# A change to a kernel

A Trainium2 kernel in raw Bass. Each change is traced through the code before it is run; then its result is given, and at the end why.

## The inputs

From the reference program:

~~~python
D_MODEL = 1024
BATCH = 1
SEQ = 256
DEPTH = 1
PLE_DIM = 256
D_POOL = 512
POOL_WINDOWS = (2, 4, 8, 16)
N_POOL_GROUPS = len(POOL_WINDOWS)
POOL_GROUP = D_POOL // N_POOL_GROUPS
D_ATTN = D_MODEL - D_POOL
N_HEADS = 8
HEAD_DIM = D_ATTN // N_HEADS
MOBA_BLOCK = 256
MOBA_TOPK = 3
Q_CHUNK = 32
NUM_BUCKETS = 32
MAX_DISTANCE = 128
D_FF = 2816
CONV_WIDTH = 3
EPS = 1e-6
D_IN = D_POOL + 3 * D_ATTN
DEPTH_2 = 2
CONV_WIDTH_2 = 512
CONV_K = 3
SWA_HEADS = 8
SWA_KV_HEADS = 2
SWA_HEAD_DIM = 64
WINDOW = 128
SWA_BLOCK = 128
GLA_HEADS = 4
GLA_DK = 64
GLA_DV = 128
GLA_GATE_RANK = 16
GLA_GATE_TAU = 16.0
GLA_CHUNK = 64
MLA_HEADS = 4
MLA_Q_RANK = 256
MLA_KV_RANK = 128
MLA_NOPE = 64
MLA_ROPE = 32
MLA_V = 128
MLA_BLOCK = 128
ROPE_THETA = 10000.0
D_FF_2 = ((-(-8 * D_MODEL // 3) + 255) // 256) * 256
ALPHA = (2.0 * DEPTH_2) ** 0.25
BETA = (8.0 * DEPTH_2) ** -0.25
LN_EPS = 1e-5
RMS_EPS = 1e-6
N_EVEN = (DEPTH_2 + 1) // 2
N_ODD = DEPTH_2 // 2
EVEN_IN = sum(EVEN_SPLITS)
def setup_inputs(seed=0):
    out = dict(first_inputs(seed))
    for name, value in second_inputs(seed + 1).items():
        if name != "x":
            out[name + "_2"] = value
    return out
def setup_inputs(seed=0):
    import zlib
    import numpy as np
    out = dict(_drawn_inputs(seed))
    spreads = {}
    factors = {'conv_b': 3.52,
     'ev_sinks_2': 8.0,
     'od_gla_w_gate_2': 3.902,
     'od_gla_b_gate_2': 8.0,
     'od_gla_norm_g_2': 8.0,
     'od_mla_q_norm_g_2': 8.0,
     'od_mla_kv_norm_g_2': 8.0}
    for name, (base, spread) in spreads.items():
        noise = np.random.default_rng([zlib.crc32(name.encode()), seed]).standard_normal(out[name].shape)
        drawn = base * np.exp(spread * noise) if base else spread * noise
        out[name] = __import__('jax').numpy.asarray(drawn.astype(out[name].dtype))
    for name, factor in factors.items():
        out[name] = (out[name] * factor).astype(out[name].dtype)
    return out
~~~

## The kernel

This version passes the check below. Parts that the changes do not touch are left out, as marked.

~~~python
from contextlib import ExitStack
import math
import numpy as np
import concourse.bass as bass
from concourse import mybir
F32 = mybir.dt.float32
F32R = mybir.dt.float32r
U8 = mybir.dt.uint8
ALU = mybir.AluOpType
ACT = mybir.ActivationFunctionType
AX_X = mybir.AxisListType.X
P = 128
SEQ = 256
D = 1024
NCH = D // P
PLE = 256
HEADS, DH = 8, 64
# ... lines 18 to 21 left out
BUCKETS, MAX_DISTANCE = 32, 128
# ... lines 23 to 26 left out
SLOTS = 6
# ... lines 28 to 48 left out
VEC, _at = {}, 0
# ... lines 50 to 53 left out
    VEC[_name] = _at
# ... lines 55 to 57 left out
class Cursor:
    def __init__(self):
        self.n, self.turn, self.per = 0, None, 0
    def at(self, more=0):
# ... lines 62 to 68 left out
class Chain:
    def __init__(self, eng, sem):
        self.eng, self.sem, self.count = eng, sem, Cursor()
    def done(self, ins):
        self.count.n += 1
        return ins.then_inc(self.sem, 1)
    def settle(self):
        self.eng.wait_ge(self.sem, self.count.at())
def build(nc, d, out):
    with ExitStack() as ctx:
        def sb(name, shape, dt=F32):
            return ctx.enter_context(nc.sbuf_tensor(name, shape, dt))
# ... lines 81 to 86 left out
        op_hi_wide = sb("op_hi", [P, NCH, SEQ + 2], F32R)
        op_lo_wide = sb("op_lo", [P, NCH, SEQ + 2], F32R)
        op_hi, op_lo = op_hi_wide[:, :, 0:SEQ], op_lo_wide[:, :, 0:SEQ]
        mix_hi = sb("mix_hi", [P, NCH, SEQ], F32R)
        mix_lo = sb("mix_lo", [P, NCH, SEQ], F32R)
        y = sb("y", [P, NCH, SEQ])
        sq = sb("sq", [P, NCH, SEQ])
        proj = sb("proj", [P, 16, SEQ])
        vtok = sb("vtok", [P, 2, 512])
        rinv = sb("rinv", [P, 512])
        tok_var = sb("tok_var", [P, 8])
        tok_rinv = sb("tok_rinv", [P, 8])
        tok_ffn = sb("tok_ffn", [P, 2])
        first = sb("first", [P, 1])
        minus_half = sb("minus_half", [P, 8])
        bias = sb("bias", [P, HEADS, 384])
# ... lines 103 to 115 stand in the diff
        rel = sb("rel", [BUCKETS + 1, HEADS])
        invc = sb("invc", [P, 4, 16])
        masks = sb("masks", [P, 2, 384])
        rope = sb("rope", [P, SEQ])
        gmask = sb("gmask", [P, len(LEVELS), P], U8)
        scan0 = sb("scan0", [P, SEQ])
        pt = sb("pt", [P, 2, SEQ])
# ... lines 123 to 134 stand in the diff
        flat = work[:, :, :].rearrange("p a b -> p (a b)")
        att = flat[:, 0:1024].rearrange("p (a b) -> p a b", a=2)
        gb, gd, ge = flat[:, 1024:1536], flat[:, 1536:2048], flat[:, 2048:2560]
        gdd = proj[:, 12:16, :].rearrange("p (a c) t -> p a (c t)", a=2)
# ... lines 139 to 141 left out
        cross = flat[:, 3584:4096].rearrange("p (a b) -> p a b", a=2)
        wide = bias[:, :, :].rearrange("p a b -> p (a b)")
# ... lines 144 to 153 stand in the diff
            p_hi_done p_split sig_done gate_z gate_zb softplus_done decay_ready decay_exp decayed
            level_done level_kept cross_kept gla_out gla_sq gla_copied
            mla_sq mla_normed rinv_ready mla_hi mla_split rope_done mla_evac
            shift_hi x_scaled x_own x_summed x_mean x_mean_copied x_centred vop_hi vop_lo gr_done
            act_step dve_step result_ready acc_done pool_step gate_summed rinv_copied out_stored""".split()
        S = {n: sem(n) for n in names}
        raw_loaded = [sem(f"raw_loaded_{s}") for s in range(SLOTS)]
        EV_IN, EV_EVEN, EV_ODD = 0, 14, 14 + 19
# ... lines 162 to 165 left out
        def bank(b, a=0, n=512):
            return ps[:, b, a:a + n]
        def chunk(b, c):
            return ps[:, b, c * SEQ:c * SEQ + SEQ]
# ... lines 170 to 175 left out
        def vcol(name, c, n=1):
            at = VEC[name] + c
            return vec[:, at:at + n]
        def fp(ap):
            return ap.bitcast(F32)
        def over(ap, n):
            return ap.unsqueeze(1).to_broadcast([ap.shape[0], n, ap.shape[1]])
# ... lines 183 to 190 left out
        def _(sp):
            sp.dma_start(vec[:], d["vec"]).then_inc(S["vec_loaded"], 16)
# ... lines 193 to 199 left out
            with sp.Fori(1, rounds) as r:
                at = [sp.snap(r * SLOTS + s) for s in range(SLOTS)]
                for s in range(SLOTS):
                    sp.wait_ge(S["split_done"], r * SLOTS + (s - SLOTS + 1))
                    sp.dma_start(raw[:, s, :], d["stream"][bass.ds(at[s], 1)].rearrange("a p n -> p (a n)")
                                 ).then_inc(raw_loaded[s], 16)
            for v in range(rounds * SLOTS, UNITS):
                sp.wait_ge(S["split_done"], v - SLOTS + 1)
                sp.dma_start(raw[:, v % SLOTS, :], d["stream"][v]).then_inc(raw_loaded[v % SLOTS], 16)
            for i in range(4):
# ... lines 210 to 216 stand in the diff
        def _(pool):
            own = Chain(pool, S["x_own"])
            def chained(ins):
                own.done(ins)
                own.settle()
# ... lines 222 to 234 left out
            pool.memset(mean_w[:, 0, :], 1.0 / D).then_inc(S["pool_const"], 1)
            pool.memset(mean_w[:, 1, :], 1.0 / 256).then_inc(S["pool_const"], 1)
            pool.memset(mean_w[:, 2, :], 1.0 / 128).then_inc(S["pool_const"], 1)
            pool.memset(minus_half[:], -0.5).then_inc(S["pool_const"], 1)
            pool.memset(pad_b[:, :, 0:16], 0.0).then_inc(S["pool_const"], 1)
            pool.memset(pad_c[:, :, 0:16], 0.0).then_inc(S["pool_const"], 1)
            pool.memset(u_pad[:, :, 0:16], 0.0).then_inc(S["pool_const"], 1)
            inverse_root(0)
# ... lines 243 to 250 stand in the diff
                chained(pool.tensor_tensor(x_sum[:], x[:, 0:4, :], x[:, 4:8, :], ALU.add))
                chained(pool.tensor_tensor(x_sum[:, 0:2, :], x_sum[:, 0:2, :], x_sum[:, 2:4, :], ALU.add))
                pool.tensor_tensor(x_sum[:, 0, :], x_sum[:, 0, :], x_sum[:, 1, :], ALU.add).then_inc(S["x_summed"], 1)
            def centre_x(n):
                pool.wait_ge(S["x_mean_copied"], n)
# ... lines 256 to 318 left out
        def _(pe):
            unit, sq_count, hidden, head_count = Cursor(), Cursor(), Cursor(), Cursor()
# ... lines 321 to 356 left out
            def in_chunk(xh, xl, first, last, by_bank=True, half=None):
                s = take()
                for c in range(NCH) if half is None else range(4 * half, 4 * half + 4):
                    w = slice(c * P, c * P + P)
                    m = three(acc(c), w_hi[:, s, w], w_lo[:, s, w], xh, xl, first and c % 2 == 0, last,
                              skip_group_check=True)
                    if last and by_bank and c in (1, 3, 5):
                        m.then_inc(S["acc_done"], 1)
                if half != 0:
                    given(m)
            def token_unit(n, xh, xl, k0, kn, last, s=None, col=0, banks=(4, 5)):
                s = take()
                for k in range(kn):
                    w = slice(k * n, k * n + n)
                    for t in range(2):
                        tok = slice(t * P, t * P + P)
                        o = bank(banks[t], 0, n)
                        a, b = xh[:, k0 + k, tok], xl[:, k0 + k, tok]
                        pe.matmul(o, a, w_hi[:, s, w], start=k0 + k == 0, stop=False)
                        pe.matmul(o, a, w_lo[:, s, w], start=False, stop=False)
                        m = pe.matmul(o, b, w_hi[:, s, w], start=False, stop=last and k == kn - 1)
                given(m)
# ... lines 379 to 391 left out
            def square_mean(b):
                def src(c):
# ... lines 394 to 410 left out
            def feed_forward(operand, free, scaled, shifted=True):
                hi, lo, n = (op_hi_wide, op_lo_wide, SEQ + 2) if shifted else (op_hi, op_lo, SEQ)
# ... lines 413 to 450 left out
            def attention(n, q, k, v, o, fillers, mixed, between={}):
                h0 = head_count.n
                fillers = [[c if isinstance(c, tuple) else (c, None) for c in f] for f in fillers]
                order = [c for f in fillers for c, _ in f]
                def filler(c, half):
                    pe.wait_ge(S["mix_ready"], mixed(c))
# ... lines 457 to 472 left out
                def values(h):
                    g = h0 + h
                    lo, free = o(h)
                    pe.wait_ge(S["probT_copied"], g + 1)
                    if free is not None:
                        pe.wait_ge(S["mix_ready"], free)
                    pe.matmul(ps[lo:lo + v(h, 0).shape[1], 7, 0:SEQ], v(h, 0), probT[:, g % 2, 0:SEQ],
                              start=True, stop=False, skip_group_check=True)
                    pe.matmul(ps[lo:lo + v(h, 0).shape[1], 7, P:SEQ], v(h, 1), probT[:, g % 2, SEQ:384],
                              start=False, stop=True, skip_group_check=True).then_inc(S["heads_done"], 1)
                for t in range(n + 2):
# ... lines 484 to 490 left out
                    for f in fillers[t][:1] if t == n else fillers[t]:
                        filler(*f)
                    if 1 <= t <= n:
                        turn(t - 1)
# ... lines 495 to 508 stand in the diff
                if c == 0:
                    first_chunks(chunk(0, 0), chunk(1, 0), 0)
                elif c > 1:
                    out_chunk(chunk(c % 4, 0))
                if c == 0:
                    pe.wait_ge(S["pool_const"], 4)
                    square_mean(6)
                    pe.wait_ge(S["consts_loaded"], 16 * len(consts))
                    pe.matmul(ps[0:HEADS, 7, 0:384], rel[:], strip, start=True, stop=True
# ... lines 518 to 541 stand in the diff
            pe.wait_ge(S["acc_free"], 2)
            pe.wait_ge(S["p_split"], 1)
            for c in range(2):
                in_chunk(p_hi[:, c, :], p_lo[:, c, :], c == 0, c == 1, by_bank=False)
            for c in range(NCH):
                if c >= 4:
                    pe.wait_ge(S["sig_done"], c - 3)
                if c == 0:
# ... lines 550 to 556 stand in the diff
                    first_chunks(chunk(0, 0), chunk(1, 0), 3)
                elif c > 1:
# ... lines 559 to 574 stand in the diff
                if i:
                    pe.wait_ge(S["decayed"], i)
# ... lines 577 to 579 left out
                for a in range(2):
                    for t in range(2):
                        at = a * SEQ + t * P
# ... lines 583 to 591 left out
            for c in range(12):
                if c >= 4:
                    pe.wait_ge(S["evac"], EV_ODD + c - 3)
# ... lines 595 to 605 left out
                if c == 4:
                    pe.wait_ge(S["evac"], EV_ODD + 1)
# ... lines 608 to 612 left out
            pe.wait_ge(S["evac"], EV_ODD + 12)
# ... lines 614 to 672 left out
            attention(
# ... lines 674 to 677 left out
                fillers=[[], [], [], [(4, 0)], [(4, 1), (5, 0)], [(5, 1), 6, 7, 0, 1, 2, 3]],
                mixed=lambda c: 17 + c - 4 if c >= 4 else 22 if c < 2 else 24,
# ... lines 680 to 687 left out
        def _(act):
            own = Chain(act, S["act_step"])
            unit, split, head_count, hidden = (Cursor() for _ in range(4))
            def split_hi():
# ... lines 692 to 695 left out
                if centred(split.n):
                    own.done(act.activation(w_hi[:, s, :], raw[:, s, :], ACT.Copy, scale=-1.0 / D,
                                            accum_out=row_mean[:, s:s + 1]))
# ... lines 699 to 704 left out
            def step(ahead=True):
                if ahead:
                    split_hi()
                unit.n += 1
            def unit_done():
                act.wait_ge(S["units_done"], unit.at())
# ... lines 711 to 732 left out
            def normed_operand(gain, shift, layer):
                accs[0] += 3
                act.wait_ge(S["units_done"], unit.at(-2))
                act.activation(op_hi_wide[:, :, SEQ:], vcol(shift, layer * 8, 8).unsqueeze(2).to_broadcast([P, NCH, 2]),
                               ACT.Copy).then_inc(S["shift_hi"], 1)
# ... lines 738 to 746 left out
            def copy_mean(n):
                act.wait_ge(S["x_mean"], n)
                act.activation(x_mean_sb, chunk(6, 0), ACT.Copy).then_inc(S["x_mean_copied"], 1)
            def copy_out(dst, src, func=ACT.Copy, scale=1.0):
                act.activation(dst, src, func, scale=scale).then_inc(S["evac"], 1)
            def probs(g, sink=None):
                r = g % 2
                act.wait_ge(S["shift_ready"], g + 1)
                act.activation(logit[:, r, 0:P], logit[:, r, 0:P], ACT.Exp, bias=stat[:, r, 0:1],
                               accum_out=stat[:, r, 2:3])
                if sink is not None:
                    act.activation(stat[:, r, 6:8], stat[:, r, 0:2], ACT.Exp, bias=vcol("sinks", sink))
                act.activation(logit[:, r, P:384], logit[:, r, P:384], ACT.Exp, bias=stat[:, r, 1:2],
                               accum_out=stat[:, r, 3:4]).then_inc(S["probs_done"], 1)
            def attention(n, fillers, sink=None, between={}):
                h0 = head_count.n
                for t in range(n + 2):
                    if t >= 2:
                        g = h0 + t - 2
                        act.wait_ge(S["probT_done"], g + 1)
                        if g >= 2:
                            act.wait_ge(S["heads_done"], g - 1)
                        act.activation(probT[:, g % 2, :], bank(6, 0, 384), ACT.Copy).then_inc(S["probT_copied"], 1)
                    for _ in range(fillers[t]):
                        step()
                    if t < n:
                        probs(h0 + t, sink and sink(t))
# ... lines 774 to 779 stand in the diff
                    for part in range(2):
                        step(ahead=not skip[0])
# ... lines 782 to 817 left out
            for name, ap in consts:
                act.dma_start(ap, d[name]).then_inc(S["consts_loaded"], 16)
            act.wait_ge(S["pool_const"], 1)
            own.done(act.activation(first[:], mean_w[:, 0, 0:1], ACT.Copy))
            act.wait_ge(S["vec_loaded"], 16)
# ... lines 823 to 833 left out
            for c in range(12):
                step()
# ... lines 836 to 850 stand in the diff
            operand_hi(x, "x_ready", gain="g_ffn_pre")
            act.wait_ge(S["late_loaded"], 16 * len(late_consts))
            act.activation(p_hi, pt[:], ACT.Copy).then_inc(S["p_hi_done"], 1)
# ... lines 854 to 860 left out
            for c in range(NCH):
                step()
# ... lines 863 to 879 stand in the diff
            def decay(i):
                act.wait_ge(S["decay_ready"], i)
# ... lines 882 to 885 left out
            for c in range(12):
                step()
                if c == 2:
                    for i in range(4):
                        act.wait_ge(S["x_scaled"], i + 1)
                        for k in (2 * i, 2 * i + 1):
                            own.done(act.activation(x[:, k, :], sq[:, k, :], ACT.Identity, bias=vcol("ln_ffn_b", k),
                                                    scale=vcol("ln_ffn_g", k)))
                    own.settle()
                    for i in range(4):
                        act.activation(pair(mix_hi, i), pair(x, i), ACT.Copy).then_inc(S["vop_hi"], 1)
                if 4 <= c < 8:
                    act.wait_ge(S["evac"], EV_ODD + c + 1)
                    act.activation(proj[:, 4 + c, :], proj[:, 4 + c, :], ACT.Silu, bias=shift_col[:, c - 4:c - 3]
                                   ).then_inc(S["gr_done"], 1)
                if c == 6:
# ... lines 902 to 906 left out
                    act.activation(ge, ge, ACT.Ln, bias=1.0).then_inc(S["softplus_done"], 1)
                if c == 8:
                    act.wait_ge(S["evac"], EV_ODD + 4)
                    own.done(act.activation(sq[:, 4:6, :], proj[:, 0:2, :], ACT.Square))
                    act.activation(sq[:, 6, :], proj[:, 3, :], ACT.Square).then_inc(S["mla_sq"], 1)
                if c == 9:
                    decay(1)
            for i in range(2, 6):
                step()
                decay(i)
                if i == 4:
                    act.wait_ge(S["mla_normed"], 1)
                    act.activation(op_hi[:, 4:7, :], y[:, 0:3, :], ACT.Copy).then_inc(S["mla_hi"], 1)
# ... lines 920 to 958 left out
        def _(dve):
            own = Chain(dve, S["dve_step"])
            unit, split, stats, hidden, head_count, ln = (Cursor() for _ in range(6))
# ... lines 962 to 972 left out
            def step(ahead=True):
                if ahead:
                    split_lo()
                unit.n += 1
            def unit_done():
                dve.wait_ge(S["units_done"], unit.at())
            def chained(ins):
                own.done(ins)
                own.settle()
# ... lines 982 to 1084 left out
            def put_mix(c, n, src, hi_scale=None):
                hi, lo = mix_hi[:, c:c + n, :], mix_lo[:, c:c + n, :]
                chained(dve.tensor_copy(hi, src))
                dve.tensor_tensor(lo, src, fp(hi), ALU.subtract).then_inc(S["mix_ready"], n)
# ... lines 1089 to 1101 left out
                    m = dve.tensor_scalar(stat[:, r, 0:2], stat[:, r, 0:2], vcol("sinks", sink), -1.0, ALU.max, ALU.mult)
# ... lines 1103 to 1112 left out
            def attention(n, tile, scale, fillers, per_chunk, sink=None, between={}):
                h0 = head_count.n
                for t in range(n + 2):
                    if 1 <= t <= n:
                        normalise(h0 + t - 1, sink and sink(t - 1))
                    if t < n:
                        logits(h0 + t, tile(t), scale, sink and sink(t))
                    if t >= 2 and (t - 1) % per_chunk == 0:
                        dve.wait_ge(S["heads_done"], h0 + t - 1)
                        put_mix(4 + (t - 1) // per_chunk - 1, 1, ps[:, 7:8, 0:SEQ])
                    if t in between:
                        between[t]()
# ... lines 1125 to 1130 stand in the diff
                dve.tensor_copy(rinv[:, 0:SEQ], chunk(b, 1)).then_inc(S["rinv_copied"], 1)
                dve.wait_ge(S["rinv_copied"], rinvs[0])
# ... lines 1133 to 1139 left out
            def split_p():
                dve.wait_ge(S["p_hi_done"], 1)
                dve.tensor_tensor(p_lo, pt[:], fp(p_hi), ALU.subtract).then_inc(S["p_split"], 1)
            def feed_forward(convolve, late=0):
# ... lines 1144 to 1148 left out
                def hidden_chunk(c, j):
# ... lines 1150 to 1152 left out
                    for part in range(2):
# ... lines 1154 to 1156 left out
                        if part == 0:
                            unit_done()
                            g = gate_n[:, c, :]
                            if convolve:
# ... lines 1161 to 1165 left out
                                dve.scalar_tensor_tensor(conv[:, c, 2:], g[:, 0:SEQ - 2], wcol(0, j), conv[:, c, 2:],
                                                         ALU.mult, ALU.add).then_inc(S["conv_done"], 1)
# ... lines 1168 to 1223 left out
            for c in range(16):
                step()
                if c == 0:
                    hand_statistic(6, RMS_EPS)
                    dve.wait_ge(S["table_ready"], 1)
                    dve.tensor_copy(table, ps[0:HEADS, 7, 0:384].rearrange("h (a b) -> h a b", a=2)
# ... lines 1230 to 1236 stand in the diff
                if c == 5:
                    dve.wait_ge(S["evac"], EV_IN + 4)
                    n = 16 + SEQ
                    chained(dve.tensor_tensor(pad_b[:, :, 1:n], u_pad[:, :, 1:n], u_pad[:, :, 0:n - 1], ALU.add))
# ... lines 1241 to 1244 left out
                if c == 7:
                    sums = [pad_b, pad_c, pad_b, pad_c]
                    for g in range(4):
                        own.done(dve.scalar_tensor_tensor(proj[:, g, :], sums[g][:, g, 16:], 0.5 ** (g + 1),
                                                          u_pad[:, g, 16:], ALU.mult, ALU.subtract))
                    own.settle()
                    for g in range(4):
                        own.done(dve.tensor_tensor(proj[:, g, 0:16], sums[g][:, g, 16:32], invc[:, g, :], ALU.mult))
# ... lines 1253 to 1266 stand in the diff
            step()
            step()
# ... lines 1269 to 1277 left out
            for c in range(18):
                step()
                if c == 13:
                    dve.wait_ge(S["evac"], EV_EVEN + 12)
                    z = proj[:, 4:8, :]
                    chained(dve.tensor_tensor(z, z, proj[:, 8:12, :], ALU.mult))
                if c == 14:
                    for tap in (2, 1, 0):
                        for g in range(4):
# ... lines 1287 to 1289 left out
                            else:
                                a = 2 - tap
                                m = dve.scalar_tensor_tensor(sq[:, g, a:], z[:, g, 0:SEQ - a], w, sq[:, g, a:],
                                                             ALU.mult, ALU.add)
                            own.done(m)
                        own.settle()
                if c == 15:
# ... lines 1297 to 1304 stand in the diff
            def decayed(i, m):
                dve.wait_ge(S["decay_exp"], i)
# ... lines 1307 to 1312 left out
                kl, _ = halves(proj[:, 6:8, :].rearrange("p a t -> p (a t)"), m)
                own.done(dve.tensor_tensor(ol, el, kl, ALU.mult))
                queries = proj[:, 4:6, :].rearrange("p a t -> p (a t)")
                for h in range(2):
# ... lines 1317 to 1324 left out
                    last = dve.tensor_tensor(dst, er, qr, ALU.mult)
# ... lines 1326 to 1354 left out
                    dve.tensor_scalar(dst, dst, bank(c, SEQ, 1), None, ALU.add).then_inc(S["evac"], 1)
                elif c < 8:
                    own.done(dve.tensor_tensor(dst, chunk(c % 4, 0), rinv[:, 0:SEQ], ALU.mult))
                    dve.tensor_copy(shift_col[:, c - 4:c - 3], bank(c % 4, SEQ, 1)).then_inc(S["evac"], 1)
# ... lines 1359 to 1410 left out
            turned = sq[lo_q, 4:8, :]
# ... lines 1412 to 1458 left out
def stream_of(i):
# ... lines 1460 to 1472 left out
    turned = lambda t: np.concatenate([t[:, 16:], t[:, :16]], 1)
# ... lines 1474 to 1495 left out
def constants():
# ... lines 1497 to 1499 left out
    half = BUCKETS // 2
    large = half + (np.log(nf / np.float32(half)) / np.float32(math.log(MAX_DISTANCE / half)) * half).astype(np.int32)
    bucket = np.where(n < half, n, np.minimum(large, BUCKETS - 1))
    strip = np.zeros((BUCKETS + 1, 384), np.float32)
    strip[bucket, np.arange(384)] = dist >= 0
    strip[BUCKETS] = np.where(dist >= 0, 0.0, NEG)
# ... lines 1506 to 1509 left out
    invc = np.stack([1.0 / np.minimum(np.arange(16) + 1, 2 ** (g + 1)) for g in range(4)])
# ... lines 1511 to 1513 left out
    ang = np.arange(SEQ, dtype=np.float32)[None, :] * inv.astype(np.float32)[:, None]
    cos, sin = np.cos(ang), np.sin(ang)
# ... lines 1516 to 1522 stand in the diff
def features(v):
    return np.ascontiguousarray(v.T.reshape(-1, P, SEQ).transpose(1, 0, 2))
# ... lines 1525 to 1546 left out
~~~

## The check

Each version is built for the chip and then run in the instruction-level simulator with its race detector on. The run must end, and the outputs must be finite and agree with the reference within bounds. A version can fail by a data race, a semaphore race, a deadlock, NaN or inf, wrong values, a read of memory that it has not written, or a refusal by the build. The simulator fills memory that was never written with NaN and refuses most reads of bytes that still belong to an earlier tile.

## Change 1, to the kernel above

~~~diff
--- before.py
+++ after.py
@@ -103,13 +103,13 @@
         logit = sb("logit", [P, 2, 384])
         probT = sb("probT", [P, 2, 384])
         stat = sb("stat", [P, 2, 8])
+        pair_stat = sb("pair_stat", [P, 2, 16])
         work = sb("work", [P, 17, SEQ])
         row_mean = sb("row_mean", [P, SLOTS])
         shift_col = sb("shift_col", [P, 4])
         x_sum = sb("x_sum", [P, 4, SEQ])
         vec = sb("vec", [P, N_VEC])
         ident = sb("ident", [P, P])
-        flip = sb("flip", [P, P])
         mean_w = sb("mean_w", [P, 3, P])
         wpool = sb("wpool", [P, 4, P])
         w_gate = sb("w_gate", [16, 256])
@@ -123,12 +123,13 @@
         ps = ctx.enter_context(nc.psum_tensor("ps", [P, 8, 512], F32))
         scratch = nc.dram_tensor("bias_rows", (HEADS, 384), F32, kind="Internal")
         gmask_f = proj[:, 12:16, :].rearrange("p a b -> p (a b)").rearrange("p (l k) -> p l k", l=len(LEVELS))
-        skew = y
         strip = work[0:BUCKETS + 1, 15:17, 0:192]
         table = work[0:HEADS, 13:15, 0:192]
         pads = work[:, 0:13, :].rearrange("p a b -> p (a b)")[:, 0:12 * (16 + SEQ)] \
             .rearrange("p (k c t) -> p k c t", k=3, c=4)
         u_pad, pad_b, pad_c = pads[:, 0], pads[:, 1], pads[:, 2]
+        pair_logit, pair_probT = (work[:, i:i + 6, :].rearrange("p a b -> p (a b)").rearrange("p (g e k) -> p g e k", g=2, e=2)
+                                  for i in (0, 6))
         h_hi, h_lo = mix_hi[:, 0:2, :], mix_lo[:, 0:2, :]
         p_hi, p_lo = mix_hi[:, 2:4, :], mix_lo[:, 2:4, :]
         h_fp, gate, conv, gate_n = (proj[:, i:i + 2, :] for i in (0, 2, 4, 6))
@@ -144,10 +145,10 @@
         mq = wide[:, 0:1024].rearrange("p (h t) -> p h t", h=4)
         mk = wide[:, 1024:2048].rearrange("p (h t) -> p h t", h=4)
         mv = wide[:, 2048:3072].rearrange("p (t n) -> p t n", t=2)
-        swa_k = y[:, 0, :]
+        swa_k, swa_v = y[:, 0, :], y[:, 1, :]
         gla_o = proj[:, 12:16, :].rearrange("p (a c) t -> p a (c t)", a=2)
-        names = """vec_loaded consts_loaded late_loaded pool_const table_ready table_copied table_stored skew_loaded
-            flip_done bias_copied split_hi_done split_done units_done sq_ready sq_summed mean_done
+        names = """vec_loaded consts_loaded late_loaded pool_const table_ready table_copied table_stored bias_loaded
+            pair_scored pair_read pair_shift pair_exp pair_scaled pair_turned pair_copied pair_summed v_turned split_hi_done split_done units_done sq_ready sq_summed mean_done
             stat_done var_ready tok_rinv_ready spread_done x_ready norm_hi operand_ready acc_free z_ready centred evac
             pooled pool_mixed mix_ready scores_done logits_done shift_ready probs_done probs_scaled
             probT_done probT_copied heads_done conv_done gate_act h_ready scaled
@@ -210,7 +211,7 @@
                 sp.wait_ge(S["result_ready"], i + 1)
                 sp.dma_start(pair(out, i), pair(x, i)).then_inc(S["out_stored"], 16)
             sp.wait_ge(S["out_stored"], 64)
-        consts = [("rel", rel[:]), ("strip", strip), ("ident", ident[:]), ("flip", flip[:]), ("invc", invc[:])]
+        consts = [("rel", rel[:]), ("strip", strip), ("ident", ident[:]), ("invc", invc[:])]
         late_consts = [("wpool", wpool[:]), ("masks", masks[:]), ("p", pt[:]), ("rope", rope[:]), ("gmask", gmask_f),
                        ("scan0", scan0[:]), ("w_gate", w_gate[:])]
         @block.gpsimd
@@ -243,8 +244,10 @@
             pool.wait_ge(S["table_copied"], 1)
             pool.dma_start(scratch.ap().rearrange("h (a b) -> h a b", a=2), table).then_inc(S["table_stored"], 16)
             pool.wait_ge(S["table_stored"], 16)
-            pool.dma_start(skew[:], bass.AP(scratch, 0, [[1, P], [384, HEADS], [1, SEQ]])
-                           ).then_inc(S["skew_loaded"], 16)
+            pool.dma_start(bias[:, :, P:384], bass.AP(scratch, 0, [[1, P], [384, HEADS], [1, SEQ]])
+                           ).then_inc(S["bias_loaded"], 16)
+            pool.dma_start(bias[:, :, 0:P], bass.AP(scratch, P, [[1, P], [384, HEADS], [1, P]])
+                           ).then_inc(S["bias_loaded"], 16)
             pool.wait_ge(S["late_loaded"], 16 * len(late_consts))
             pool.tensor_copy(gmask[:], gmask_f).then_inc(S["pool_const"], 1)
             def sum_x():
@@ -495,14 +498,35 @@
                     for f in last:
                         filler(*f)
                 head_count.n += n
-            def bias_tile(h):
-                if h >= 4:
-                    pe.wait_ge(S["bias_copied"], h - 3)
-                else:
-                    pe.wait_ge(S["evac"], EV_IN + 9 + h)
-                pe.matmul(bank(h % 4, 0, P), flip[:], skew[:, h, P:SEQ], start=True, stop=True)
-                pe.matmul(bank(h % 4, P, SEQ), flip[:], skew[:, h, :], start=True, stop=True
-                          ).then_inc(S["flip_done"], 1)
+            def pair_scores(g, q, k):
+                if g:
+                    pe.wait_ge(S["pair_read"], g)
+                for e in range(2):
+                    pe.matmul(bank(4 + e, 0, P), q(e)[:, 0:P], k(e)[:, 0:P], start=True, stop=True)
+                for e in range(2):
+                    m = pe.matmul(bank(4 + e, P, SEQ), q(e)[:, P:SEQ], k(e), start=True, stop=True)
+                m.then_inc(S["pair_scored"], 1)
+            def pair_turn(g, mixed):
+                pe.wait_ge(S["pair_scaled"], g + 1)
+                pe.wait_ge(S["mix_ready"], mixed)
+                for e in range(2):
+                    for j in range(3):
+                        m = pe.transpose(bank(6 + e, j * P, P), pair_logit[:, g % 2, e, j * P:j * P + P], ident[:])
+                m.then_inc(S["pair_turned"], 1)
+            def pair_values(g, v):
+                pe.wait_ge(S["pair_copied"], g + 1)
+                rows, t = (slice(0, 64), slice(64, 128)), pair_probT[:, g % 2]
+                for e in range(2):
+                    pe.matmul(ps[rows[e], 6, 384:512], v(e, 0), t[:, e, 0:P], start=True, stop=True, skip_group_check=True)
+                for e in range(2):
+                    pe.matmul(ps[rows[e], 7, 384:512], v(e, 0), t[:, e, P:SEQ], start=True, stop=False, skip_group_check=True)
+                for e in range(2):
+                    m = pe.matmul(ps[rows[e], 7, 384:512], v(e, 1), t[:, e, SEQ:384], start=False, stop=True,
+                                  skip_group_check=True)
+                m.then_inc(S["pair_summed"], 1)
+            def mix_filler(c, mixed, half=None):
+                pe.wait_ge(S["mix_ready"], mixed)
+                in_chunk(mix_hi[:, c, :], mix_lo[:, c, :], c == 0, c == 7, half=half)
             for c in range(12):
                 if c >= 4:
                     pe.wait_ge(S["evac"], EV_IN + c - 3)
@@ -518,24 +542,44 @@
                               ).then_inc(S["table_ready"], 1)
                 if c == 2:
                     spread([(0, 6, SEQ), (1, 6, SEQ + P)])
-            pe.wait_ge(S["skew_loaded"], 16)
+            def moba_scores(p):
+                pair_scores(p, lambda e: proj[e * 64:e * 64 + 64, 4 + p, :], lambda e: proj[e * 64:e * 64 + 64, 8 + p, :])
+            def moba_values(p):
+                pair_values(p, lambda e, t: vtok[:, t, p * P + e * 64:p * P + e * 64 + 64])
             for i in range(4):
-                token_unit(512, op_hi, op_lo, 2 * i, 2, i == 3)
-                bias_tile(2 * i)
-                bias_tile(2 * i + 1)
-            pe.wait_ge(S["late_loaded"], 16 * len(late_consts))
-            pe.wait_ge(S["pooled"], 1)
-            for g in range(4):
-                m = pe.matmul(chunk(6 + g // 2, g % 2), wpool[:, g, :], proj[:, g, :], start=True, stop=True)
-            m.then_inc(S["pool_mixed"], 1)
+                if i == 3:
+                    pe.wait_ge(S["evac"], EV_IN + 12)
+                    moba_scores(0)
+                token_unit(512, op_hi, op_lo, 2 * i, 2, i == 3, banks=(6, 7))
+                if i == 1:
+                    pe.wait_ge(S["late_loaded"], 16 * len(late_consts))
+                    pe.wait_ge(S["pooled"], 1)
+                    pe.wait_ge(S["evac"], EV_IN + 10)
+                    for g in range(4):
+                        m = pe.matmul(chunk(g // 2, g % 2), wpool[:, g, :], proj[:, g, :], start=True, stop=True)
+                    m.then_inc(S["pool_mixed"], 1)
+            moba_scores(1)
+            mix_filler(0, 4)
             pe.wait_ge(S["evac"], EV_IN + 14)
-            attention(
-                HEADS,
-                q=lambda h: proj[h % 2 * 64:h % 2 * 64 + 64, 4 + h // 2, :],
-                k=lambda h: proj[h % 2 * 64:h % 2 * 64 + 64, 8 + h // 2, :],
-                v=lambda h, t: vtok[:, t, h * 64:h * 64 + 64],
-                o=lambda h: (h % 2 * 64, 4 + h // 2 if h % 2 == 0 else None),
-                fillers=[[0], [1], [2], [(3, 0)], [(3, 1)], [(4, 0)], [(4, 1)], [(5, 0)], [(5, 1), (6, 0)], [(6, 1), 7]], mixed=lambda c: c + 1)
+            pair_turn(0, 4)
+            moba_scores(2)
+            mix_filler(1, 4)
+            moba_values(0)
+            mix_filler(2, 4)
+            pair_turn(1, 5)
+            moba_scores(3)
+            mix_filler(3, 4)
+            moba_values(1)
+            mix_filler(4, 5, 0)
+            pair_turn(2, 6)
+            mix_filler(4, 5, 1)
+            moba_values(2)
+            mix_filler(5, 6)
+            pair_turn(3, 7)
+            mix_filler(6, 7, 0)
+            moba_values(3)
+            mix_filler(6, 7, 1)
+            mix_filler(7, 8)
             mean_square(7)
             feed_forward(1, ("acc_free", 1), 1, shifted=False)
             mean_square(7)
@@ -550,7 +594,7 @@
                     first_chunks(chunk(5, 0), chunk(6, 0), 2)
                 elif c > 1:
                     out_chunk(chunk(4 + (c + 1) % 4, 0))
-            for c in range(17):
+            for c in range(18):
                 if c >= 4:
                     pe.wait_ge(S["evac"], EV_EVEN + c - 3)
                 if c == 0:
@@ -559,16 +603,40 @@
                     out_chunk(chunk(c % 4, 0))
                 if c == 8:
                     mean_of_x(chunk(6, 0))
-            token_unit(128, op_hi, op_lo, 0, 8, True)
+            def swa_scores(p):
+                pair_scores(4 + p, lambda e: proj[e * 64:e * 64 + 64, 12 + p, :], lambda e: swa_k[e * 64:e * 64 + 64, :])
+            def swa_values(p):
+                pair_values(4 + p, lambda e, t: vtok[:, t, e * 64:e * 64 + 64])
+            pe.wait_ge(S["evac"], EV_EVEN + 17)
+            swa_scores(0)
+            mix_filler(0, 12)
+            pe.wait_ge(S["evac"], EV_EVEN + 18)
+            pe.wait_ge(S["x_mean_copied"], 1)
+            for t in range(2):
+                m = pe.transpose(bank(6, t * P, P), swa_v[:, t * P:t * P + P], ident[:])
+            m.then_inc(S["v_turned"], 1)
+            swa_scores(1)
+            mix_filler(1, 12)
             pe.wait_ge(S["evac"], EV_EVEN + 19)
-            pe.wait_ge(S["x_mean_copied"], 1)
-            attention(
-                HEADS,
-                q=lambda h: proj[h % 2 * 64:h % 2 * 64 + 64, 12 + h // 2, :],
-                k=lambda h: swa_k[h % 2 * 64:h % 2 * 64 + 64, :],
-                v=lambda h, t: vtok[:, t, h % 2 * 64:h % 2 * 64 + 64],
-                o=lambda h: (h % 2 * 64, 12 + h // 2 if h % 2 == 0 else None),
-                fillers=[[0], [1], [2], [(3, 0)], [(3, 1)], [(4, 0)], [(4, 1)], [(5, 0)], [(5, 1), (6, 0)], [(6, 1), 7]], mixed=lambda c: c + 9)
+            pair_turn(4, 12)
+            swa_scores(2)
+            mix_filler(2, 12)
+            swa_values(0)
+            mix_filler(3, 12, 0)
+            pair_turn(5, 13)
+            swa_scores(3)
+            mix_filler(3, 12, 1)
+            swa_values(1)
+            mix_filler(4, 13)
+            pair_turn(6, 14)
+            mix_filler(5, 14, 0)
+            swa_values(2)
+            mix_filler(5, 14, 1)
+            pair_turn(7, 15)
+            mix_filler(6, 15, 0)
+            swa_values(3)
+            mix_filler(6, 15, 1)
+            mix_filler(7, 16)
             feed_forward(4, ("z_ready", 4), 2)
             def level(i):
                 b = level_bank[i]
@@ -774,6 +842,40 @@
                     if t in between:
                         between[t]()
                 head_count.n += n
+            def pair_exp(g, sink):
+                r = g % 2
+                act.wait_ge(S["pair_shift"], g + 1)
+                if sink:
+                    act.activation(pair_stat[:, r, 12:16], pair_stat[:, r, 12:16], ACT.Exp)
+                for b, cols in enumerate((slice(0, P), slice(P, 384))):
+                    for e in range(2):
+                        i = 2 * b + e
+                        m = act.activation(pair_logit[:, r, e, cols], pair_logit[:, r, e, cols], ACT.Exp,
+                                           bias=pair_stat[:, r, i:i + 1], accum_out=pair_stat[:, r, 4 + i:5 + i])
+                m.then_inc(S["pair_exp"], 1)
+            def pair_copy(g):
+                act.wait_ge(S["pair_turned"], g + 1)
+                if g >= 2:
+                    act.wait_ge(S["pair_summed"], g - 1)
+                act.activation(pair_probT[:, g % 2], ps[:, 6:8, 0:384], ACT.Copy).then_inc(S["pair_copied"], 1)
+            def pair_attention(g, values_ready, sink=False):
+                step()
+                pair_exp(g, sink)
+                values_ready()
+                step()
+                pair_exp(g + 1, sink)
+                pair_copy(g)
+                pair_exp(g + 2, sink)
+                step()
+                pair_copy(g + 1)
+                pair_exp(g + 3, sink)
+                step()
+                pair_copy(g + 2)
+                step()
+                step()
+                pair_copy(g + 3)
+                step()
+                step()
             def feed_forward(convolve, late=0, mean=0):
                 j0 = hidden.n
                 def hidden_chunk(c, j):
@@ -836,15 +938,14 @@
             unit_done()
             for name, ap in late_consts:
                 act.dma_start(ap, d[name]).then_inc(S["late_loaded"], 16)
-            for i in range(4):
-                step()
-                for h in (2 * i, 2 * i + 1):
-                    act.wait_ge(S["flip_done"], h + 1)
-                    act.activation(bias[:, h, :], bank(h % 4, 0, 384), ACT.Copy).then_inc(S["bias_copied"], 1)
-            unit_done()
-            for t in range(2):
-                copy_out(vtok[:, t, :], bank(4 + t), scale=tok_rinv[:, t:t + 1])
-            attention(HEADS, [1, 1, 1, 0, 1, 0, 1, 0, 1, 2])
+            for _ in range(4):
+                step()
+            v_units = unit.n
+            def moba_values_ready():
+                act.wait_ge(S["units_done"], v_units)
+                for t in range(2):
+                    copy_out(vtok[:, t, :], bank(6 + t), scale=tok_rinv[:, t:t + 1])
+            pair_attention(0, moba_values_ready)
             for b in range(4):
                 acc_complete(b)
                 squares(b, bank2(b))
@@ -863,17 +964,16 @@
                 unit_done()
                 act.activation(sq[:, c, :], chunk(4 + (c + 1) % 4, 0), ACT.Sigmoid).then_inc(S["sig_done"], 1)
             operand_hi(x, "x_ready")
-            for c in range(17):
+            for c in range(18):
                 step()
                 unit_done()
-                copy_out(proj[:, c, :] if c < 16 else swa_k, chunk(c % 4, 0))
+                copy_out(proj[:, c, :] if c < 16 else (swa_k, swa_v)[c - 16], chunk(c % 4, 0))
                 if c == 9:
                     copy_mean(1)
-            step()
-            unit_done()
-            for t in range(2):
-                copy_out(vtok[:, t, 0:P], bank(4 + t, 0, P))
-            attention(HEADS, [1, 1, 1, 0, 1, 0, 1, 0, 1, 2], sink=lambda h: h // 2 + 4 * (h % 2))
+            def swa_values_ready():
+                act.wait_ge(S["v_turned"], 1)
+                copy_out(vtok[:, :, 0:P], bank(6, 0, SEQ).rearrange("p (t n) -> p t n", t=2))
+            pair_attention(4, swa_values_ready, sink=True)
             normed_operand("ln_mix_g", "ln_mix_b", 0)
             feed_forward(False, mean=2)
             normed_operand("ln_ffn_g", "ln_ffn_b", 0)
@@ -1125,6 +1225,69 @@
                     for _ in range(fillers[t]):
                         step()
                 head_count.n += n
+            def sinks_of(g):
+                at = VEC["sinks"] + g % 4
+                return over(vec[:, at:at + 5:4], 2)
+            def by_block(v):
+                return v.rearrange("p (b e) -> p b e", b=2)
+            def pair_shift(g, tile, sink):
+                r = g % 2
+                dve.wait_ge(S["pair_scored"], g + 1)
+                if g >= 2:
+                    dve.wait_ge(S["pair_turned"], g - 1)
+                dve.scalar_tensor_tensor(pair_logit[:, r], ps[:, 4:6, 0:384], DH ** -0.5, tile, ALU.mult, ALU.add
+                                         ).then_inc(S["pair_read"], 1)
+                dve.wait_ge(S["pair_read"], g + 1)
+                own.done(dve.reduce_max(pair_stat[:, r, 0:2], pair_logit[:, r, :, 0:P], AX_X))
+                chained(dve.reduce_max(pair_stat[:, r, 2:4], pair_logit[:, r, :, P:384], AX_X))
+                top = pair_stat[:, r, 0:4]
+                if sink:
+                    chained(dve.tensor_tensor(by_block(top), by_block(top), sinks_of(g), ALU.max))
+                    chained(dve.tensor_scalar(top, top, -1.0, None, ALU.mult))
+                    m = dve.tensor_tensor(by_block(pair_stat[:, r, 12:16]), by_block(top), sinks_of(g), ALU.add)
+                else:
+                    m = dve.tensor_scalar(top, top, -1.0, None, ALU.mult)
+                m.then_inc(S["pair_shift"], 1)
+            def pair_scale(g, sink):
+                r = g % 2
+                total, share = pair_stat[:, r, 4:8], pair_stat[:, r, 8:12]
+                dve.wait_ge(S["pair_exp"], g + 1)
+                if sink:
+                    chained(dve.tensor_tensor(total, total, pair_stat[:, r, 12:16], ALU.add))
+                chained(dve.reciprocal(share, total))
+                for b, cols in enumerate((slice(0, P), slice(P, 384))):
+                    v = pair_logit[:, r, :, cols]
+                    m = dve.tensor_tensor(v, v, share[:, 2 * b:2 * b + 2].unsqueeze(2).to_broadcast(list(v.shape)), ALU.mult)
+                    if b == 0:
+                        own.done(m)
+                m.then_inc(S["pair_scaled"], 1)
+            def pair_mix(g, turned):
+                dve.wait_ge(S["pair_summed"], g + 1)
+                c = 4 + g % 4
+                hi, lo = (v[:, c, :].rearrange("p (t k) -> p t k", t=2) for v in (mix_hi, mix_lo))
+                src = ps[:, 6:8, 384:512][:, :, ::-1] if turned else ps[:, 6:8, 384:512]
+                chained(dve.tensor_copy(hi, src))
+                dve.tensor_tensor(lo, src, fp(hi), ALU.subtract).then_inc(S["mix_ready"], 1)
+            def pair_attention(g, tile, turned, sink=False):
+                step()
+                pair_scale(g, sink)
+                pair_shift(g + 1, tile(1), sink)
+                step()
+                pair_shift(g + 2, tile(2), sink)
+                pair_scale(g + 1, sink)
+                pair_mix(g, turned)
+                step()
+                pair_shift(g + 3, tile(3), sink)
+                pair_scale(g + 2, sink)
+                pair_mix(g + 1, turned)
+                step()
+                pair_scale(g + 3, sink)
+                pair_mix(g + 2, turned)
+                step()
+                step()
+                pair_mix(g + 3, turned)
+                step()
+                step()
             def copy_rinv(b):
                 rinvs[0] += 1
                 dve.wait_ge(S["spread_done"], stats.n)
@@ -1230,7 +1393,12 @@
                                     ).then_inc(S["table_copied"], 1)
                     dve.wait_ge(S["spread_done"], 1)
                     chained(dve.tensor_copy(rinv[:, 0:SEQ], chunk(6, 1)))
-                if c < 12:
+                if 4 <= c < 8:
+                    unit_done()
+                    dve.tensor_tensor(proj[:, c, :].rearrange("p (t k) -> p t k", t=2)[:, :, ::-1],
+                                      chunk(c % 4, 0).rearrange("p (t k) -> p t k", t=2),
+                                      rinv[:, 0:SEQ].rearrange("p (t k) -> p t k", t=2), ALU.mult).then_inc(S["evac"], 1)
+                elif c < 12:
                     unit_done()
                     dve.tensor_tensor(u_pad[:, c, 16:] if c < 4 else proj[:, c, :], chunk(c % 4, 0), rinv[:, 0:SEQ],
                                       ALU.mult).then_inc(S["evac"], 1)
@@ -1253,14 +1421,16 @@
                     own.settle()
                     dve.tensor_tensor(proj[:, 0:4, 0:16], proj[:, 0:4, 0:16], u_pad[:, :, 16:32], ALU.subtract
                                       ).then_inc(S["pooled"], 1)
-            dve.wait_ge(S["pool_mixed"], 1)
-            for g in range(4):
-                src = chunk(6 + g // 2, g % 2)
-                chained(dve.tensor_scalar(mix_hi[:, g, :], src, vcol("pool_scale", g), None, ALU.mult))
-                dve.scalar_tensor_tensor(mix_lo[:, g, :], src, vcol("pool_scale", g), fp(mix_hi[:, g, :]),
-                                         ALU.mult, ALU.subtract).then_inc(S["mix_ready"], 1)
-            dve.wait_ge(S["bias_copied"], HEADS)
-            attention(HEADS, lambda h: bias[:, h, :], DH ** -0.5, [1, 1, 1, 0, 1, 0, 1, 0, 1, 2], 2)
+                if c == 14:
+                    dve.wait_ge(S["pool_mixed"], 1)
+                    for g in range(4):
+                        src = chunk(g // 2, g % 2)
+                        chained(dve.tensor_scalar(mix_hi[:, g, :], src, vcol("pool_scale", g), None, ALU.mult))
+                        dve.scalar_tensor_tensor(mix_lo[:, g, :], src, vcol("pool_scale", g), fp(mix_hi[:, g, :]),
+                                                 ALU.mult, ALU.subtract).then_inc(S["mix_ready"], 1)
+            dve.wait_ge(S["bias_loaded"], 32)
+            pair_shift(0, bias[:, 0:2, :], False)
+            pair_attention(0, lambda p: bias[:, 2 * p:2 * p + 2, :], turned=True)
             post_norm("g_mix_post", operand="g_ffn_pre")
             feed_forward(True)
             post_norm("g_ffn_post", deferred=True)
@@ -1297,8 +1467,8 @@
                     chained(dve.tensor_tensor(sq[:, 0:4, :], sq[:, 0:4, :], proj[:, 0:4, :], ALU.mult))
                 if c == 16:
                     put_mix(0, 4, sq[:, 0:4, :])
-            attention(HEADS, lambda h: masks[:, 1, :], DH ** -0.5, [1, 1, 1, 0, 1, 0, 1, 0, 1, 2], 2,
-                      sink=lambda h: h // 2 + 4 * (h % 2))
+            pair_shift(4, over(masks[:, 1, :], 2), True)
+            pair_attention(4, lambda p: over(masks[:, 1, :], 2), turned=False, sink=True)
             layer_norm("ln_mix_g", "ln_mix_b", 0)
             feed_forward(False)
             layer_norm("ln_ffn_g", "ln_ffn_b", 0)
@@ -1516,7 +1686,7 @@
     rope = np.zeros((P, SEQ))
     rope[64:96] = np.concatenate([cos, cos])
     rope[96:128] = np.concatenate([-sin, sin])
-    return {"strip": strip.reshape(BUCKETS + 1, 2, 192), "flip": np.eye(P)[::-1], "ident": np.eye(P),
+    return {"strip": strip.reshape(BUCKETS + 1, 2, 192), "ident": np.eye(P),
             "invc": np.tile(invc[None], (P, 1, 1)), "masks": np.stack([causal, window], 1), "rope": rope,
             "gmask": np.stack(gmask, 1),
             "scan0": np.tile(((np.arange(SEQ) % GLA_CHUNK) != 0)[None], (P, 1))}
~~~

### Trace

1. Hunks in order.
- Adds `pair_stat`; drops `flip` and `skew`. `pair_logit` and `pair_probT` alias `work` rows 0..5 and 6..11; `swa_v` is `y[:, 1, :]`. New `pair_*` and `v_turned` semaphores.
- Pool: two DMAs write `bias` directly, `bias_loaded` to 32.
- PE: `bias_tile` is replaced by `pair_scores` (banks 4, 5), `pair_turn` (banks 6, 7, columns 0:384) and `pair_values` (banks 6, 7, columns 384:512). Token units use banks 6, 7; the pool mix uses banks 0, 1.
- PE second layer: 18 chunks, with v as chunk 17 and then transposed.
- ACT and DVE: `pair_attention` schedules; DVE reverses query chunks 4..7. The constants lose `flip`.

2. Are the bias values right without the flip? `bias[p,h,128+j]` = scratch[h, p+j], and `bias[p,h,j]` = scratch[h, 128+p+j]. The old tile held these rows with partition 127-p. Queries in `proj[:, 4..7]` are now written with `[:, :, ::-1]` in each block of 128, so logit row p is query 127-p. `pair_mix(turned=True)` reverses the output columns. The largest index is 382 of 384. DVE waits `bias_loaded` 32, the full count of both DMAs, so the values close.

3. Shapes and aliases. Six rows of 256 are 1536 = 2·2·384. `ps[:, 4:6, 0:384]`, `bias[:, 0:2, :]` and `pair_logit[:, r]` are all [128,2,384]. The pads occupy rows 0..12, and their last read carries `pooled`. PE waits for it before `pool_mixed`, and DVE waits `pool_mixed` at c == 14, before `pair_shift(0)`. The strip and table rows 13..16 are untouched. Sinks: `vec[:, at:at+5:4]` gives p and p+4, which is the old h//2 + 4·(h%2).

4. First layer, banks 0..3. Chunks 8 and 9 use banks 0 and 1. The pool mix waits `evac` 10, so both are drained. `mix_filler(0, 4)` waits `mix_ready` 4, raised after DVE reads the pool results from banks 0 and 1. Chunks 10 and 11 are in banks 2 and 3, and PE waited `EV_IN + 12` before `moba_scores(0)`. All four accumulator banks are ordered.

5. First layer, banks 4..7. `moba_scores(1)` waits `pair_read` 1. ACT copies `vtok` from banks 6 and 7, and PE waits `evac` 14 before `pair_turn(0, 4)`. `pair_values(0)` waits `pair_copied` 1. `pair_turn(1, 5)` waits `mix_ready` 5, after `pair_mix(0)` has read. Turns 2 and 3 wait 6 and 7. The final `mix_filler(7, 8)` precedes `mean_square(7)`. No two engines meet in a bank.

6. Accumulation bits. In `pair_values`, bank 7 rows 0:64 and 64:128 each start a group. The PSUM page of the Trainium skill says a start clears the bank only on the quadrants written, so e = 1 leaves e = 0 intact. The bank 6 matmuls are single groups and do not clear bank 7.

7. Could the schedules deadlock? DVE raises shift 0 and read 1; ACT does exp 0; PE does scores 1, filler 0, then turn 0 after scaled 1. DVE `pair_shift(2)` needs turned 1 and scored 3; PE issues turn 0 and then scores 2, neither needing shift 2. ACT copy 0 precedes exp 2. For shift 3, turned 2 follows scaled 2 and mix 5, both earlier on DVE. The last `pair_mix(3)` follows values 3. No cycle appears.

8. Second layer, v. The weight slice `k * n` with n = 128 equals the chunk slice c·128, so the unit bytes can stay the same. ACT copies chunk 17 to `swa_v`; PE waits `EV_EVEN + 18` before transposing. ACT waits `v_turned` and makes one copy, giving 18 + 1 = 19 = EV_ODD - EV_EVEN. The counts agree.

9. Second layer, banks 0..3. Chunk c goes to `chunk(c % 4, 0)`: chunk 16 in bank 0, chunk 17 in bank 1. PE then runs `pe.wait_ge(S["evac"], EV_EVEN + 17)`, `swa_scores(0)`, `mix_filler(0, 12)`, and only afterwards `pe.wait_ge(S["evac"], EV_EVEN + 18)`. Count 17 covers chunks 0..16. The read of chunk 17 in bank 1 raises 18.
The filler calls `in_chunk` with half None and writes `acc(0)` to `acc(7)`. The body of `acc` is left out, but starts on even c, `acc_done` at 1, 3, 5, and `for b in range(4): acc_complete(b)` place two chunks in each of banks 0..3. Then `acc(2)` starts bank 1.

10. Does another wait order that write after ACT's read of chunk 17? `mix_ready` 12 comes from `put_mix(0, 4, ...)` at DVE c == 16, and no printed wait there concerns chunk 17's evacuation. `pair_read` is already 4 from the first layer. `take()` waits for the split weights of unit 18. ACT's `step()` has an `ahead` argument and separate `split` and `unit` cursors, so splitting runs ahead of use; the split for unit 18 would then be issued before ACT's `unit_done` and copy of chunk 17. The exact lead is in left-out lines; only a lead of zero would put it after the copy.
After count 17 ACT still runs a weight split and then the copy, while PE does four score matmuls and a few accumulator matmuls. Nothing visible orders PE's write to bank 1 after ACT's read.

11. The remaining places. `swa_scores(0)` reads proj 12 and `swa_k`, covered by 17. Banks 4 and 5 held the sigmoid inputs, which ACT read earlier in its program than evac 17. Bank 6 is protected by `x_mean_copied` before the v transposes. Turns 4..7 wait `mix_ready` 12..15, matching the previous mixes. Other users of `y[:, 1, :]` are left out and are not guessed at.

12. Weighing: values, counts and the first layer close. The open place is `mix_filler(0, 12)` before the wait for `EV_EVEN + 18`: a PE write into bank 1 against the ACT read of chunk 17. The forecast is a PSUM race, with doubt left by the hidden split lead and `acc` mapping.

Verdict before the run: it fails with a data race (chance of passing: 30 in 100).

### Result

The version failed with a data race.

~~~text
PsumBankConflict: PSUM bank conflict (core 0): PE WRITE(ps) and the earlier Activation READ(ps) both use PSUM bank 1, partitions 0-31, and nothing orders them: the earlier instruction is Activation instruction #250 and engine PE is only synchronized with Activation instructions through #247.
Prior Instruction I-5270 : ACT Activation wait:S[units_done]>=118 out=[dt.float32@y_set+256:[[2048, 128], [1, 256]]] in=[dt.float32@ps_set+512:[[4096, 128], [1, 256]], 0, 1, 0] func=ActivationFunctionType.Copy  update:S[evac]++1
Current Instruction I-2399 :  PE Matmult out=[dt.float32@ps_set+512:[[4096, 128], [1, 256]]] in=[dt.float32r@mix_hi_set:[[2048, 128], [1, 256]], dt.float32r@w_hi_set+4352:[[6144, 128], [1, 128]]] start_tensor_calc=True stop_tensor_calc=False tile_size=(128, 128) tile_position=(0, 0) 
~~~

## Trying a fix

Steps 9 and 10 found this fault. Activation instruction #250 is ACT's chunk 17 copy into `swa_v` (`y_set+256`); PE is synchronized only through #247. `w_hi_set+4352` is slot 4, `c` = 2 of `mix_filler(0, 12)`, whose write starts bank 1. The count 18 must precede it.

~~~diff
--- before.py
+++ after.py
@@ -610,6 +610,6 @@
             pe.wait_ge(S["evac"], EV_EVEN + 17)
             swa_scores(0)
+            pe.wait_ge(S["evac"], EV_EVEN + 18)
             mix_filler(0, 12)
-            pe.wait_ge(S["evac"], EV_EVEN + 18)
             pe.wait_ge(S["x_mean_copied"], 1)
             for t in range(2):
~~~

The wait for count 18 now stands before every filler write, so ACT's reads of chunks 16 and 17 in banks 0 and 1 precede it. ACT's copy needs only unit 17, which PE has already finished, so no new cycle is visible. No count or allocation changes. The remaining risk is a later fault that the race hid, in the sink path, the transposed v or left-out users of `y` and `work`; a pass is more likely. Chance of passing: 77 in 100.

The patched version passed the check.

The pass confirms the wait's new place; the patched version was not run on a chip. The patch cures the fault: the count is raised by the read itself. It gives up overlap of that copy with the filler's first matmuls, likely in bank 0. In the forecast, "needs only unit 17" is wrong: 17 is the chunk's number, and ACT's `step()` also stands before the copy. What `split_hi` in that step waits for is in left-out lines, so the passing run, not the printed code, shows that no cycle closes there.

## Why change 1 failed

The PSUM page of the Trainium skill decides it: two engines in one bank and quadrant need an order between them, and overlap raises `PSUM_COLLISION`. Before the change, PE waited for `EV_EVEN + 19` ahead of its attention fillers.

A chip is exposed too (not run): overlap can give wrong read data, and a matmul landing earlier would replace v, since the bytes coincide.

The trace in hindsight. Steps 9 and 10 decided it, and both hold. Two points there rested on left-out lines. The message bears out the inferred `acc` mapping where bank 1 starts. It also settles that the weight split's lead does not order the copy before the filler here. The trace named no second fault, and the patched version's pass shows none in this check.

To carry over. When work moves ahead of an evacuation wait, find which PSUM bank and quadrants each chunk not yet counted occupies, and check that something orders that chunk's read before the first write there by another engine.
